# A change to a kernel

A Trainium2 kernel in raw Bass. Each change is traced through the code before it is run; then its result is given, and at the end why.

## The inputs

From the reference program:

~~~python
D_MODEL = 2048
BATCH = 1
SEQ = 256
DEPTH = 1
HEAD_DIM = 128
A_HEADS = 8
A_WIDTH = A_HEADS * HEAD_DIM
IDX_HEADS = 16
IDX_DIM = 64
TOPK_MAX = 256
B_HEADS = 4
B_WIDTH = B_HEADS * 2 * HEAD_DIM
Q_BLOCK = 128
ROPE_THETA = 10000.0
NORM_EPS = 1e-6
SUBLN_EPS = 1e-5
SPLIT_SIZES = (
    A_WIDTH, A_WIDTH, A_WIDTH, A_WIDTH,
    IDX_HEADS * IDX_DIM, IDX_DIM, IDX_HEADS,
    B_WIDTH, B_WIDTH, B_WIDTH, B_WIDTH,
    D_MODEL, D_MODEL,
)
IN_COLS = sum(SPLIT_SIZES)
kernel_name = 'hybrid_dsa_diffattn_gated_merge'
_drawn_inputs = setup_inputs
def setup_inputs(seed: int = 0) -> dict:
    key = jax.random.key(seed)
    ks = jax.random.split(key, 16)
    f32 = jnp.float32
    x = jax.random.normal(ks[0], (BATCH, SEQ, D_MODEL), f32)
    positions = jnp.broadcast_to(jnp.arange(SEQ, dtype=jnp.int32), (BATCH, SEQ))
    norm_gain = 1.0 + 0.02 * jax.random.normal(ks[1], (DEPTH, D_MODEL), f32)
    w_in = jax.random.normal(ks[2], (DEPTH, D_MODEL, IN_COLS), f32) * D_MODEL ** -0.5
    a_q_gain = 1.0 + 0.02 * jax.random.normal(ks[3], (DEPTH, HEAD_DIM), f32)
    a_k_gain = 1.0 + 0.02 * jax.random.normal(ks[4], (DEPTH, HEAD_DIM), f32)
    b_q_gain = 1.0 + 0.02 * jax.random.normal(ks[5], (DEPTH, HEAD_DIM), f32)
    b_k_gain = 1.0 + 0.02 * jax.random.normal(ks[6], (DEPTH, HEAD_DIM), f32)
    lambda_q1 = 0.1 * jax.random.normal(ks[7], (DEPTH, HEAD_DIM), f32)
    lambda_k1 = 0.1 * jax.random.normal(ks[8], (DEPTH, HEAD_DIM), f32)
    lambda_q2 = 0.1 * jax.random.normal(ks[9], (DEPTH, HEAD_DIM), f32)
    lambda_k2 = 0.1 * jax.random.normal(ks[10], (DEPTH, HEAD_DIM), f32)
    b_subln_gain = 1.0 + 0.02 * jax.random.normal(ks[11], (DEPTH, 2 * HEAD_DIM), f32)
    w_o_a = jax.random.normal(ks[12], (DEPTH, A_WIDTH, D_MODEL), f32) * A_WIDTH ** -0.5
    w_o_b = jax.random.normal(ks[13], (DEPTH, B_WIDTH, D_MODEL), f32) * B_WIDTH ** -0.5
    w_out = jax.random.normal(ks[14], (DEPTH, D_MODEL, D_MODEL), f32) * D_MODEL ** -0.5
    return {'x': x, 'positions': positions, 'norm_gain': norm_gain, 'w_in': w_in,
            'a_q_gain': a_q_gain, 'a_k_gain': a_k_gain, 'b_q_gain': b_q_gain, 'b_k_gain': b_k_gain,
            'lambda_q1': lambda_q1, 'lambda_k1': lambda_k1, 'lambda_q2': lambda_q2, 'lambda_k2': lambda_k2,
            'b_subln_gain': b_subln_gain, 'w_o_a': w_o_a, 'w_o_b': w_o_b, 'w_out': w_out}
def setup_inputs(seed=0):
    import zlib
    import numpy as np
    out = dict(_drawn_inputs(seed))
    spreads = {}
    factors = {'norm_gain': 4.18,
     'a_q_gain': 8.0,
     'a_k_gain': 8.0,
     'b_q_gain': 8.0,
     'b_k_gain': 8.0,
     'lambda_k1': 57.728,
     'lambda_q2': 7.039,
     'lambda_k2': 4.773,
     'b_subln_gain': 27.199,
     'lambda_q1': 8.0}
    for name, (base, spread) in spreads.items():
        noise = np.random.default_rng([zlib.crc32(name.encode()), seed]).standard_normal(out[name].shape)
        drawn = base * np.exp(spread * noise) if base else spread * noise
        out[name] = __import__('jax').numpy.asarray(drawn.astype(out[name].dtype))
    for name, factor in factors.items():
        out[name] = (out[name] * factor).astype(out[name].dtype)
    return out
~~~

## The kernel

This version passes the check below. Parts that the changes do not touch are left out, as marked.

~~~python
from contextlib import ExitStack
import concourse.bass as bass
from concourse import mybir
from concourse.alu_op_type import AluOpType as ALU
ACT = mybir.ActivationFunctionType
F32 = mybir.dt.float32
F32R = mybir.dt.float32r
I32 = mybir.dt.int32
P = 128
D = 2048
S = 256
LAST_PIECES = ((0, slice(0, 512)), (1, slice(0, 256)), (1, slice(256, 512)))
RT = S // P
KT = D // P
HD = 128
IDX_HEADS, IDX_DIM = 16, 64
TOPK = S // 4
A_HEADS, B_HEADS = 8, 4
NORM_EPS, SUBLN_EPS = 1e-6, 1e-5
LAMBDA_INIT = 0.2
SCALE = HD ** -0.5
IDX_SCALE = IDX_HEADS ** -0.5 * IDX_DIM ** -0.5
CW = 512
BLOCK = 32
# ... lines 25 to 31 stand in the diff
WARM_UP = 9
KIWI = IDX_DIM + IDX_HEADS
IDX_W = (384, 384, 256 + KIWI)
IDX_BLOCKS = tuple(w // P for w in IDX_W)
A_W = A_HEADS * HD
COL = {}
_at = 0
for _name, _width in (("qa", A_W), ("ka", A_W), ("va", A_W), ("ga", A_W), ("qi", A_W), ("kiwi", KIWI),
                      ("qb", A_W), ("kb", A_W), ("vb", A_W), ("gb", A_W), ("ma", D), ("mb", D)):
    COL[_name] = _at
    _at += _width
IN_COLS = _at
C_QK, C_V, C_G, C_M = 3, 11, 15, 19
# ... lines 45 to 50 left out
U_A = U_TOPK + CK
U_B = U_A + 4 * A_HEADS
# ... lines 53 to 63 left out
PACKED = 2
FIRST_UNITS = tuple((c, i) for i in range(CK) for c in range(PACKED))
FIRST_END = 2 * CK - 1
assert IDX_W[0] == IDX_W[1]
def chunk_end(c):
    return FIRST_END if isinstance(c, int) and c == 0 else c * CK + CK
# ... lines 70 to 77 stand in the diff
    at = (c - C_INDEX) % 2 * CK + i
    h = at - 1 if at <= 4 else at // 2 + 1 if at % 2 == 0 else None
    if at == 0 or h is None or h >= 8:
        return None
    return (c - C_INDEX) // 2 * 8 + h
def index_homes(c, h):
    h = h % 8
    wide = (chunk_bank(c + 1), chunk_bank(c + 1) + 1, 4, 5)[h // 4 * 2 + h % 2]
    return (6 + h % 2, h // 2 * P), (wide, h // 2 % 2 * S)
def chunk_bank(c):
    return 6 if c == PACKED else 2 * ((c + 1) % 2)
def build_layer(nc, x, x_columns, positions, w_in, a_q_gain, a_k_gain, b_q_gain, b_k_gain,
# ... lines 90 to 92 left out
    with ExitStack() as ctx:
        place = [-(-nc.sbuf_base // 64) * 64]
        def sb(name, shape, dt=F32, at=None):
            size = 4
            for n in shape[1:]:
                size *= n
            offset = place[0] if at is None else at
            if at is None:
                place[0] += -(-size // 64) * 64
                assert place[0] <= nc.sbuf_usable_end, (name, place[0])
            return nc.alloc_sbuf_tensor_at(name, shape, dt, offset=offset)
        def sem(name):
            return ctx.enter_context(nc.semaphore(name))
        raw = sb("raw", [P, RING, 2, CW])
        hi = sb("hi", [P, RING, 2, CW], F32R)
        lo = sb("lo", [P, RING, 2, CW], F32R)
        hT_hi = sb("hT_hi", [P, KT, S], F32R)
        hT_lo_flat = sb("hT_lo", [P, KT * LO_W + P // 2], F32R)
        hT_lo = hT_lo_flat[:, 0:KT * LO_W].rearrange("p (k n) -> p k n", n=LO_W)
        def lo_rows(k, r):
            return hT_lo[:, k, r * LO_STEP:r * LO_STEP + P]
        def packed_rows(k):
            return hT_lo[:, k, P // 2:P // 2 + P]
# ... lines 116 to 122 stand in the diff
        v_at = place[0]
        v = sb("v", [P, RT, 2 * A_W])
        v_r = sb("v_r", [P, RT, 2 * A_W], F32R, at=v_at)
        g_at = place[0]
        g = sb("g", [P, RT, 2 * A_W])
        g_r = sb("g_r", [P, RT, 2 * A_W], F32R, at=g_at)
        m_at = place[0]
        m = sb("m", [P, RT, 2 * D])
        m_r = sb("m_r", [P, RT, 2 * D], F32R, at=m_at)
        xt = sb("xt", [P, X_FRONT + KT * S], at=m_at)
        gainT, freq = xt[:, 0:KT], xt[:, KT:X_FRONT]
        K_LO, Q_LO, K_FIRST = slice(0, S), slice(S, S + P), slice(S + P, CW)
        K_LO_0, K_LO_1 = slice(0, P), slice(P, S)
        def of_map(t, part, home):
            return home[:, t % 2, t // 2 * CW + part.start:t // 2 * CW + part.stop]
        def of_four(n, part, home):
            maps = home[:, :, :].rearrange("p r (j s) -> p j r s", s=CW)
            first = {0: 0, 1: 0, 2: 4, 3: 4}[(n - C_QK) // 2] + 2 * ((n - C_QK) % 2)
            return maps[:, first:first + 2, :, part]
# ... lines 142 to 144 left out
        def x_tile(k):
            return xt[:, X_FRONT + k * S:X_FRONT + (k + 1) * S]
        vb_hi = qk_hi[:, 0:8, :].rearrange("p (r b) s -> p r (b s)", r=RT)
        vb_lo = v_r[:, :, A_W:2 * A_W]
        ident_r = sb("ident_r", [P, P], F32R)
        stage_at = place[0]
        stage = sb("stage", [P, RT, CW])
        stage_r = sb("stage_r", [P, RT, CW], F32R, at=stage_at)
        roped_at = place[0]
        roped = sb("roped", [P, RT, CW])
        roped_r = sb("roped_r", [P, RT, CW], F32R, at=roped_at)
        swapped_at = place[0]
        swapped = sb("swapped", [P, RT, CW])
        swapped_r = sb("swapped_r", [P, RT, CW], F32R, at=swapped_at)
        turned_home = nc.dram_tensor("turned", (P, RT * CW), F32, kind="Internal").ap()
        turned_rows = turned_home.rearrange("(q j) (c n) -> c j q n", j=BLOCK, c=P // BLOCK)
        def blocks_of(t):
            return t[:, :, :].rearrange("p r (b c i) -> p c (r b) i", c=P // BLOCK, i=BLOCK)
        landing = v[:, 0, A_W:2 * A_W]
        KEPT = 8 * 16
# ... lines 165 to 171 stand in the diff
        def by_three(t):
            return t.rearrange("p b (q i) -> p b q i", i=BLOCK)
        def columns_of(r):
            return landing.rearrange("p (q r a b i) -> p r a b q i", q=P // BLOCK, r=RT, a=2, i=BLOCK)[:, r]
# ... lines 176 to 179 left out
        def four_blocks(first):
            return qkT[:, first:first + 4, :].rearrange("p b s -> p (b s)")
# ... lines 182 to 189 left out
        QB_COLS = 3 * P
# ... lines 191 to 196 left out
        probsT = [work_flat[2][:, i * QB_COLS:(i + 1) * QB_COLS] for i in range(2)]
# ... lines 198 to 216 left out
        ss_x, ms_x, rstd = small[:, 0:2], small[:, 2:4], small[:, 4:6]
        ss_h, ms_h, r_h = small[:, 8:16], small[:, 16:24], small[:, 24:32]
        lam_s, lam_e, neg_lam = small[:, 32:34], small[:, 34:36], small[:, 36:37]
        max_s, neg_max, sum_p = small[:, 40:44], small[:, 44:48], small[:, 48:52]
        inv_p, mix = small[:, 52:56], small[:, 56:58]
# ... lines 222 to 237 left out
        tab_ci = g[:, 1, 0:128].rearrange("p (r d) -> p r d", r=RT)
        tab_si = g[:, 1, 128:256].rearrange("p (r d) -> p r d", r=RT)
        ps = ctx.enter_context(nc.psum_tensor("ps", [P, 8, CW], F32))
        T0, S0 = 4, 6
# ... lines 242 to 245 left out
        raw_landed = [sem(f"raw_landed_{i}") for i in range(RING)]
# ... lines 247 to 255 left out
        chunk_out, tail_out = sem("chunk_out"), sem("tail_out")
# ... lines 257 to 259 left out
        lam_sums, lam_exps = sem("lam_sums"), sem("lam_exps")
        x_squares, rstd_ready = sem("x_squares"), sem("rstd_ready")
        h_squares, r_h_ready, rope_done = sem("h_squares"), sem("r_h_ready"), sem("rope_done")
        qk_turned, turned_kept, turned_back = sem("qk_turned"), sem("turned_kept"), sem("turned_back")
        qkT_ready, qk_lo_ready = sem("qkT_ready"), sem("qk_lo_ready")
        index_turns, indexT_ready, index_lo_ready = sem("index_turns"), sem("indexT_ready"), sem("index_lo_ready")
        index_kept, index_back = ([sem(f"index_{what}_{n}") for n in range(C_QK)] for what in ("kept", "back"))
        idx_scores, idx_relu, idx_added = sem("idx_scores"), sem("idx_relu"), sem("idx_added")
        scores, neg_max_ready, probs_ready = sem("scores"), sem("neg_max_ready"), sem("probs_ready")
        probsT_psum, probsT_ready, heads_psum, og_ready = (sem("probsT_psum"), sem("probsT_ready"),
                                                           sem("heads_psum"), sem("og_ready"))
# ... lines 271 to 281 left out
        def _(sp):
            def load_x(j):
                at = slice(X_FRONT + X_CUTS[j] * S, X_FRONT + X_CUTS[j + 1] * S)
                sp.dma_start(xt[:, at], x_columns[:, at]).then_inc(x_landed[j], 16)
            def load_x_own(part):
                r, at = part // 2, slice((part % 2) * (D // 2), (part % 2 + 1) * (D // 2))
                sp.dma_start(x_own[:, r, at], x_rows[:, r, at]).then_inc(x_own_landed[r], 16)
# ... lines 289 to 294 left out
            def load(slot, u, weights, k0, col, width=CW):
                if not isinstance(u, int) or u >= RING:
                    sp.wait_ge(lo_ready, u - (RING - 1))
                src = weights[0][k0 * P:(k0 + 2) * P, bass.ds(col, width)].rearrange("(k p) n -> p k n", p=P)
                sp.dma_start(raw[:, slot, :, 0:width], src).then_inc(raw_landed[slot], 16)
            def load_chunk(c, col, width=CW):
                for i in range(CK):
                    load(i % RING, c * CK + i, w_in, 2 * i, col, width)
# ... lines 303 to 310 left out
            for u in range(EARLY, 2 * CK):
# ... lines 312 to 314 left out
                load(u % RING, u, w_in, 2 * i, COL["qi"] + c * IDX_W[0], IDX_W[0])
                if u == EARLY + 1:
                    sp.dma_start(pos_i[:, :], positions).then_inc(phases_landed, 16)
                if (c, i) in X_OWN_AFTER:
                    load_x_own(X_OWN_AFTER.index((c, i)))
# ... lines 320 to 322 left out
            for c, col in ((2, COL["qi"] + IDX_W[0] + IDX_W[1]),):
                for i in range(CK):
                    load(i % RING, c * CK + i, w_in, 2 * i, col, IDX_W[c])
                    if (c, i) in X_OWN_AFTER:
# ... lines 327 to 335 stand in the diff
            with sp.Fori(0, 8) as n:
                load_chunk(n + C_M, n * CW + COL["ma"])
            def load_projections(n):
                for b, weights in enumerate((w_o_a, w_o_b)):
                    for i in range(4):
                        load(i, n * 8 + (U_O + 4 * b + i), weights, 2 * i, n * CW)
            load_projections(0)
            sp.wait_ge(split_lo, 16)
            sp.dma_start(g[:, :, :], x_rows).then_inc(res_landed, 16)
            with sp.Fori(1, 4) as n:
                load_projections(n)
            with sp.Fori(0, 4) as n:
                for i in range(CK):
                    load(i % RING, n * CK + (U_W + i), w_out, 2 * i, n * CW)
            for n in range(3):
                sp.wait_ge(tail_out, 8 + n + 1)
                sp.dma_start(out_rows[:, :, n * CW:(n + 1) * CW],
                             g[:, :, n * CW:(n + 1) * CW]).then_inc(out_landed, 16)
            for n, (r, cols) in enumerate(LAST_PIECES):
# ... lines 355 to 357 left out
                sp.wait_ge(tail_out, 11 + n + 1)
                sp.dma_start(out_rows[:, r, at], g[:, r, at]).then_inc(out_landed, 16)
            sp.wait_ge(out_landed, (3 + len(LAST_PIECES)) * 16)
        @block.gpsimd
        def _(pool):
# ... lines 363 to 376 left out
            def mark(ins):
                ins.then_inc(pool_wrote, 1)
                wrote[0] = wrote[0] + 1
            def settle():
                pool.wait_ge(pool_wrote, wrote[0])
# ... lines 382 to 396 left out
            settle()
            for source, part, left in ((ang, TWO_PI_1, red2), (red2, TWO_PI_2, red3), (red3, TWO_PI_3, red4)):
                mark(ts(turns, red1, -part, None, ALU.mult))
                settle()
                mark(tt(left, turns, source, ALU.add))
                settle()
            mark(ts(ang, red4, PI_BELOW, -PI_BELOW, ALU.min, ALU.max))
            settle()
            mark(ts(turns, ang, 0.0, None, ALU.max))
            mark(ts(red1, ang, 0.0, None, ALU.min))
            settle()
            tt(absr, turns, red1, ALU.subtract).then_inc(reduced, 1)
            pool.wait_ge(sin_ready, 2)
            mark(ts(nsin_t, sin_t, -1.0, None, ALU.mult))
            settle()
            rows = [[t[:, r * 64:(r + 1) * 64] for t in (cos_t, nsin_t, sin_t)] for r in range(RT)]
            for r, (c_r, *s_r) in enumerate(rows):
                for b in range(2):
                    half_b = slice(b * 32, b * 32 + 32)
                    nc.gpsimd.tensor_copy(tab_ci[:, r, half_b], c_r[:, 0:64:2]).then_inc(index_tables_ready, 1)
# ... lines 417 to 422 stand in the diff
                    tt(tab_c[:, :, r, half_b], gains[:, :, half_b],
                       c_r.unsqueeze(1).to_broadcast(half_shape), ALU.mult).then_inc(tables_ready, 1)
                    tt(tab_s[:, :, r, half_b], gains[:, :, other],
                       s_r[b].unsqueeze(1).to_broadcast(half_shape), ALU.mult).then_inc(tables_ready, 1)
            ts(sub_gain[:, :], sub_gain[:, :], 1.0 - LAMBDA_INIT, None, ALU.mult).then_inc(tables_ready, 1)
            pool.wait_ge(x_squares, RT)
            root(rstd, ms_x, ss_x, D, RT, NORM_EPS).then_inc(rstd_ready, 1)
            def keep_index(t):
                pool.wait_ge(index_turns, t + 1)
                pool.dma_start(index_home[t], index_turned[t]).then_inc(index_kept[t], 16)
            keep_index(0)
            keep_index(1)
# ... lines 435 to 443 stand in the diff
                        to = index_landing[t][c * BLOCK:(c + 1) * BLOCK, :]
# ... lines 445 to 450 stand in the diff
                    pool.wait_ge(lam_sums, 1)
                else:
                    pool.wait_ge(qk_lo_ready, n)
                for c in range(P // BLOCK):
                    to = landing[c * BLOCK:(c + 1) * BLOCK, :]
                    pool.dma_start(to.rearrange("j (q n) -> j q n", q=P // BLOCK), turned_rows[c]).then_inc(turned_back, 16)
# ... lines 457 to 465 left out
            for h in range(B_HEADS):
# ... lines 467 to 472 left out
                root(r_o, ms_o, ss_o, 2 * HD, RT, SUBLN_EPS).then_inc(r_o_ready, 1)
# ... lines 474 to 480 left out
            for n in range(3):
                pool.wait_ge(merged_turned, n + 1)
                pool.wait_ge(turned_back, 64 * n + 4 * KEPT)
# ... lines 484 to 487 left out
                for c in range(P // BLOCK):
                    to = roped[c * BLOCK:(c + 1) * BLOCK, :, :].rearrange("j r n -> j (r n)")
                    pool.dma_start(to.rearrange("j (q n) -> j q n", q=P // BLOCK), turned_rows[c]).then_inc(turned_back, 16)
        @block.tensor
        def _(pe):
# ... lines 493 to 527 left out
            def w_in_unit(c, i, bank, width=CW):
                if not isinstance(c, int) or c >= 2:
                    if i == 0 and not (isinstance(c, int) and c == PACKED):
                        pe.wait_ge(chunk_out, c - 1)
# ... lines 532 to 553 left out
            def index_scores(c):
                eight = INDEX_CHUNKS.index(c)
                if eight == 0:
                    pe.wait_ge(indexT_ready, C_QK)
                    pe.wait_ge(index_lo_ready, C_QK)
                else:
                    pe.wait_ge(idx_relu, 8)
                pe.wait_ge(chunk_out, c)
# ... lines 562 to 585 left out
            def weighted_values(pT, bank, col, width):
                o = ps[:, bank, :]
                mm(o[:, 0:width], pT[:, 0:P], v[:, 0, col:col + width], start=True, stop=True)
                mm(o[:, width:2 * width], pT[:, P:2 * P], v[:, 0, col:col + width], start=True, stop=False)
                mm(o[:, width:2 * width], pT[:, 2 * P:3 * P], v[:, 1, col:col + width],
                   start=False, stop=True).then_inc(heads_psum, 1)
            def split_values(hi_T, col):
# ... lines 593 to 600 left out
                ins.then_inc(heads_psum, 1)
            for c in range(C_V, C_O):
                for i in range(CK):
# ... lines 604 to 606 left out
                    if c - 1 in INDEX_CHUNKS and i == 0:
                        pe.wait_ge(idx_relu, 8 * INDEX_CHUNKS.index(c - 1) + 4)
                    if U_A <= u < U_B:
                        h, step = divmod(u - U_A, 4)
                        if step == 0:
                            if h < 2:
                                pe.wait_ge(idx_relu, IDX_HEADS)
                                pe.wait_ge(ident_ready, 1)
                                pe.wait_ge(qkT_ready, 8)
# ... lines 616 to 626 stand in the diff
                        h, step = divmod(u - U_B, 8)
                        if step == 0:
                            pe.wait_ge(og_ready, A_HEADS + h)
                            for n in range(2):
                                qk_scores(A_HEADS + 2 * h + n, QB + 2 * h + n, KB + 2 * h + n, S0 + n)
                        if step == 4:
                            pe.wait_ge(mixed, h + 1)
                            transpose_probs(probs_r[0], h)
                        if step == 5:
# ... lines 636 to 638 left out
                            split_values(pT_hi[h % 2], 2 * h * HD)
# ... lines 640 to 644 left out
            def projections(n):
                for branch in range(2):
                    for i in range(4):
                        first = isinstance(n, int)
                        if i == 0 and first:
                            pe.wait_ge(chunk_out, C_O - 1 + branch)
                            pe.wait_ge(split_lo, 8 + 4 * (branch + 1))
                        if i == 0 and not first:
                            pe.wait_ge(tail_out, n * 2 + (branch - 1))
# ... lines 654 to 699 left out
        def _(act):
# ... lines 701 to 721 left out
            def gated_hi(a, r):
                if a == 0 and r == 0:
                    act.wait_ge(heads_psum, A_HEADS + B_HEADS)
# ... lines 725 to 728 left out
            def make_hi(u, slot, turn, width=CW):
                act.wait_ge(raw_landed[slot], turn * 16 + 16)
                if not isinstance(u, int) or u >= RING:
                    act.wait_ge(unit_done, u - (RING - 1))
# ... lines 733 to 736 left out
            def chunk_to(c, dst, func=ACT.Copy, bank=None, width=CW):
# ... lines 738 to 744 left out
                if isinstance(c, int) and c == C_QK - 1:
                    for r in range(RT):
                        ins = activation(kst[:, r, :], ps[:, bank + r, width:width + KIWI], func)
                ins.then_inc(chunk_out, 1)
            def index_chunk(n):
                if n > 0:
                    act.wait_ge(rope_done, n)
                width = IDX_BLOCKS[n] * P
                chunk_to(n, lambda r: stage[:, r, 0:width], width=width)
            def qk_chunk(n, bank):
                act.wait_ge(rope_done, n)
                chunk_to(n, lambda r: stage[:, r, :], bank=bank)
                act.wait_ge(chunk_out, n + 1)
                if n > C_QK:
                    act.wait_ge(turned_kept, 16 * (n - C_QK))
                for r in range(RT):
                    for h in range(4):
                        at = slice(h * HD, (h + 1) * HD)
                        j = 4 * r + h
                        ins = activation(swapped[:, r, at], stage[:, r, at], ACT.Square,
                                         accum_out=ss_h[:, j:j + 1])
# ... lines 766 to 771 stand in the diff
                               ACT.Copy).then_inc(qkT_ready, 1)
                else:
                    for r in range(RT):
                        activation(by_blocks(of_blocks(n, slice(r * P, (r + 1) * P), qk_hi)), columns_of(r), ACT.Copy)
                    activation(by_blocks(of_four(n, K_FIRST, m)), columns_of(0), ACT.Copy).then_inc(qkT_ready, 1)
            def index_T_out(n):
                act.wait_ge(index_back[n], 64)
                first, blocks = QI + sum(IDX_BLOCKS[:n]), IDX_BLOCKS[n]
                activation(by_three(qk_hi[:, first:first + blocks, P:S]), index_columns(n, 1)[:, 0:blocks], ACT.Copy)
                ins = activation(by_three(qkT[:, first:first + blocks, 0:P]), index_columns(n, 0)[:, 0:blocks], ACT.Copy)
# ... lines 782 to 794 left out
            for u in range(1, FIRST_END):
# ... lines 796 to 800 left out
                else:
                    make_hi(u, u % RING, u // RING, IDX_W[0])
            for c in range(1, C_QK + 2):
                for i in range(FIRST_END - RING - CK if c == 1 else 0, CK):
                    if (c, i) == (1, 4):
# ... lines 806 to 831 stand in the diff
                act.wait_ge(neg_max_ready, tile + 1)
                for t, at in enumerate((slice(0, P), slice(P, QB_COLS))):
                    j = 2 * n + t
                    ins = activation(probs[buf][:, at], masked[buf][:, at], ACT.Exp, scale=SCALE,
                                     bias=neg_max[:, j:j + 1], accum_out=sum_p[:, j:j + 1])
                ins.then_inc(probs_ready, 1)
            def probsT_out(head, buf):
                act.wait_ge(probsT_psum, head + 1)
                activation(probsT[buf] if head < A_HEADS else pT_hi[buf], ps[:, T0 + buf, 0:QB_COLS], ACT.Copy).then_inc(probsT_ready, 1)
            for c in range(C_V, C_O):
                for i in range(CK):
                    u = c * CK + i
                    if i == 0:
                        if c == C_V:
                            qk_chunk(c - 1, chunk_bank(c - 1))
                        elif c <= C_G:
                            at = (c - 1 - C_V) * CW
                            chunk_to(c - 1, lambda r: v[:, r, at:at + CW])
                        elif c <= C_M:
                            at = (c - 1 - C_G) * CW
# ... lines 852 to 868 left out
                    if c == U_TOPK // CK and i in (2, 4):
                        at = slice((i - 2) // 2 * CW, i // 2 * CW)
                        act.wait_ge(chunk_out, C_G)
                        activation(vb_hi[:, :, at], v[:, :, A_W:2 * A_W][:, :, at], ACT.Copy).then_inc(vb_hi_ready, 1)
                    if U_A <= u < U_B:
                        h, step = divmod(u - U_A, 4)
# ... lines 875 to 878 left out
                    if U_B <= u < U_OGT:
                        h, step = divmod(u - U_B, 8)
# ... lines 881 to 888 left out
                        if step == 5:
                            act.wait_ge(heads_psum, A_HEADS + h + 1)
# ... lines 891 to 894 left out
                    if u >= U_OGT and i % 2 == 0:
                        n = (u - U_OGT) // 2
                        gated_hi(n // 2, n % 2)
                        if n >= 1 and n <= 6:
                            act.wait_ge(chunk_out, C_M + n)
                            part = m[:, :, (n - 1) * CW:n * CW]
                            activation(part, part, ACT.Sigmoid).then_inc(gates_ready, 1)
                    make_hi_ahead(c, i)
            def merged_hi(n):
                act.wait_ge(turned_back, 64 * n + 4 * KEPT + 64)
# ... lines 905 to 923 left out
        def _(dve):
            tt, stt, ts = nc.vector.tensor_tensor, nc.vector.scalar_tensor_tensor, nc.vector.tensor_scalar
            wrote = [0]
            def mark(ins):
                ins.then_inc(dve_wrote, 1)
                wrote[0] = wrote[0] + 1
            def settle():
                dve.wait_ge(dve_wrote, wrote[0])
# ... lines 932 to 950 left out
            def rope_products(n, width, cos_of, sin_of, rows, cols=CW):
                heads, hw = cols // width, width // 2
                src, cos_out, sin_out = (t[:, :, 0:cols].rearrange("p r (h d) -> p r h d", d=width)
                                         for t in (stage, roped, swapped))
                if 0 in rows and 0 < n < C_QK:
                    dve.wait_ge(index_turns, n)
                if 0 in rows and n > C_QK:
                    dve.wait_ge(turned_kept, 16 * (n - C_QK))
                for r in rows:
                    c_tab = cos_of(r).unsqueeze(1).to_broadcast([P, heads, width])
                    mark(tt(cos_out[:, r], src[:, r], c_tab, ALU.mult))
                    for b in range(2):
                        half_b, other = slice(b * hw, (b + 1) * hw), slice((1 - b) * hw, (2 - b) * hw)
                        s_tab = sin_of(r)[:, half_b].unsqueeze(1).to_broadcast([P, heads, hw])
                        mark(tt(sin_out[:, r, :, half_b], src[:, r, :, other], s_tab, ALU.mult))
            def rope_sum(cols=CW):
                settle()
                tt(roped[:, :, 0:cols], roped[:, :, 0:cols], swapped[:, :, 0:cols], ALU.add).then_inc(rope_done, 1)
            def norm_rope(n, i_tab, step):
                if step == 0:
                    if isinstance(n, int) and n == C_QK:
                        dve.wait_ge(tables_ready, 4 * RT + 1)
                    dve.wait_ge(r_h_ready, n - (C_QK - 1))
                    src = stage[:, :, :].rearrange("p r (h d) -> p (r h) d", d=HD)
                    mark(tt(src, src, r_h.unsqueeze(2).to_broadcast([P, 8, HD]), ALU.mult))
                elif step == 1:
                    settle()
                    rope_products(n, HD, lambda r: tab_c[:, bass.ds(i_tab, 1), r, :].squeeze(1),
                                  lambda r: tab_s[:, bass.ds(i_tab, 1), r, :].squeeze(1), range(RT))
                else:
                    rope_sum()
            def index_rope(n, step):
                if step == 0:
                    dve.wait_ge(index_tables_ready, 4 * RT)
                    dve.wait_ge(chunk_out, n + 1)
                    if n < PACKED:
# ... lines 987 to 993 stand in the diff
            def turned_by_row_tile(n):
                return index_turned[n].rearrange("p (c r b i) -> p r c b i", c=P // BLOCK, r=RT, i=BLOCK)
            def index_turn(n):
                dve.wait_ge(rope_done, n + 1)
# ... lines 998 to 1004 left out
                else:
                    mark(ins)
            def index_key():
                dve.wait_ge(rstd_ready, 1)
                mark(stt(rstd_2, rstd, IDX_SCALE, rstd, ALU.mult, ALU.mult))
                for r in range(RT):
                    own = rstd[:, r:r + 1]
                    mark(stt(k_cos[:, r], kst[:, r, 0:IDX_DIM], own, tab_ci[:, r], ALU.mult, ALU.mult))
                    for b in range(2):
                        half_b, other = slice(b * 32, b * 32 + 32), slice(32 - b * 32, 64 - b * 32)
                        mark(stt(k_swap[:, r, half_b], kst[:, r, other], own, tab_si[:, r, half_b], ALU.mult, ALU.mult))
                settle()
                for r in range(RT):
                    mark(ts(w_idx[:, r, :], kst[:, r, IDX_DIM:KIWI], rstd_2[:, r:r + 1], None, ALU.mult))
                for b in range(2):
                    mark(tt(kr[:, :, b * IDX_DIM:(b + 1) * IDX_DIM], k_cos, k_swap, ALU.add))
                settle()
                for r in range(RT):
                    src = kr[:, r, :].rearrange("p (c i) -> p c i", i=BLOCK)
                    ins = nc.vector.transpose(turned_by_row_tile(C_QK - 1)[:, r, :, IDX_BLOCKS[-1]], src)
                ins.then_inc(index_turns, 1)
            def index_lo_out(n):
# ... lines 1027 to 1034 left out
                ins.then_inc(index_lo_ready, 1)
            def turn(n):
                dve.wait_ge(rope_done, n + 1)
# ... lines 1038 to 1045 left out
            ts(hT_hi[:, 0, :], x_tile(0), gainT[:, 0:1], None, ALU.mult).then_inc(x_hi_first, 1)
# ... lines 1047 to 1054 left out
            for u in range(1, FIRST_END):
                if FIRST_UNITS[u][0] == 0:
                    x_lo(FIRST_UNITS[u][1])
                make_lo(u, u % RING, IDX_W[0])
            for c in range(1, C_QK + 2):
                for i in range(FIRST_END - RING - CK if c == 1 else 0, CK):
                    if c == 4 and i == 4:
                        dve.wait_ge(consts_landed, 9 * 16)
                        mark(tt(lam_prod[:, 0], lams[:, 0], lams[:, 1], ALU.mult))
                        mark(tt(lam_prod[:, 1], lams[:, 2], lams[:, 3], ALU.mult))
# ... lines 1065 to 1079 stand in the diff
                for i in range(CK):
                    if 1 <= i <= 3:
# ... lines 1082 to 1090 stand in the diff
                dve.wait_ge(scores, tile + 1)
                for t, at in enumerate((slice(0, P), slice(P, QB_COLS))):
                    j = 2 * n + t
                    mark(nc.vector.tensor_tensor_reduce(
                        out=masked[buf][:, at], in0=ps[:, bank, at], in1=bias[:, at], scale=1.0, scalar=MARK,
                        op0=ALU.add, op1=ALU.max, accum_out=max_s[:, j:j + 1]))
                settle()
                ts(neg_max[:, 2 * n:2 * n + 2], max_s[:, 2 * n:2 * n + 2], -SCALE, None,
                   ALU.mult).then_inc(neg_max_ready, 1)
            def turn_gated(a):
                dve.wait_ge(og_ready, (8, 8, 10, 12)[a])
                for r in range(RT):
                    src = g[:, r, a * CW:(a + 1) * CW].rearrange("p (b c i) -> p c b i", c=P // BLOCK, i=BLOCK)
                    to = gated_turned[a].rearrange("p (c r n) -> p r c n", c=P // BLOCK, r=RT)[:, r]
                    ins = nc.vector.transpose(to.rearrange("p c (b i) -> p c b i", i=BLOCK), src)
                ins.then_inc(gated_turns, 1)
            def gated_lo(a, r):
# ... lines 1108 to 1113 stand in the diff
                for t, at in enumerate(tiles):
                    mark(nc.vector.max(top8[:, t], score[:, at]))
                settle()
                for t, at in enumerate(tiles):
                    mark(nc.vector.match_replace(score[:, at], top8[:, t], score[:, at], MARK))
            for c in range(C_V, C_O):
                for i in range(CK):
                    u = c * CK + i
                    if c == C_V and 1 <= i <= 3:
                        norm_rope(c - 1, 3, i - 1)
# ... lines 1124 to 1128 left out
                    if h is not None:
# ... lines 1130 to 1132 left out
                        settle()
                        for t, at in enumerate((slice(0, P), slice(P, QB_COLS))):
                            ins = stt(score[:, at], rel[h % 4][:, at], w_idx[:, t, h:h + 1],
                                      (bias_b if h == 0 else score)[:, at], ALU.mult, ALU.add)
                            if t == 0:
                                mark(ins)
# ... lines 1139 to 1142 left out
                    if u == U_A - 1:
                        settle()
                        mark(ts(bias_a[:, :], score[:, :], 0.5 * MARK, NEG, ALU.is_gt, ALU.mult))
                        settle()
                        mark(tt(bias_a[:, :], bias_a[:, :], bias_b[:, :], ALU.add))
                        settle()
                    if U_A <= u < U_B:
                        h, step = divmod(u - U_A, 4)
# ... lines 1151 to 1172 stand in the diff
                            dve.wait_ge(chunk_out, C_M)
                        part = g[:, r, A_W:2 * A_W].rearrange("p (h d) -> p h d", d=2 * HD)
                        mark(tt(part, part, sub_gain[:, :].unsqueeze(1).to_broadcast([P, B_HEADS, 2 * HD]), ALU.mult))
                    if U_B <= u < U_OGT:
                        h, step = divmod(u - U_B, 8)
                        if step == 0:
                            for n in range(2):
                                masked_max(n, S0 + n, bias_b, n, A_HEADS + 2 * h + n)
                        if step == 2:
                            dve.wait_ge(probs_ready, A_HEADS + 2 * h + 2)
                            mark(nc.vector.reciprocal(inv_p, sum_p))
                            if h == 0:
                                dve.wait_ge(lam_exps, 1)
                                mark(stt(neg_lam, lam_e[:, 1:2], -LAMBDA_INIT, lam_e[:, 0:1],
                                         ALU.add, ALU.subtract))
                            settle()
                            mark(stt(mix, sum_p[:, 0:2], neg_lam, inv_p[:, 2:4], ALU.mult, ALU.mult))
                            settle()
                            for t, at in enumerate((slice(0, P), slice(P, QB_COLS))):
                                ins = stt(probs[0][:, at], probs[1][:, at], mix[:, t:t + 1], probs[0][:, at],
                                          ALU.mult, ALU.add)
                            ins.then_inc(mixed, 1)
                        if step == 3:
                            dve.wait_ge(probsT_ready, A_HEADS + h + 1)
                            tt(pT_lo[:, :], ps[:, T0 + h % 2, 0:QB_COLS], pT_hi[h % 2].bitcast(F32),
                               ALU.subtract).then_inc(pT_lo_ready, 1)
                        if step == 6:
# ... lines 1200 to 1202 left out
                            for t in range(RT):
                                at = A_W + h * 2 * HD
                                part = g[:, t, at:at + 2 * HD]
                                ins = stt(part, ps[:, S0, t * 2 * HD:(t + 1) * 2 * HD], f_o[:, t:t + 1], part,
                                          ALU.mult, ALU.mult)
                            ins.then_inc(og_ready, 1)
# ... lines 1209 to 1214 left out
            def add_residual(u, n):
# ... lines 1216 to 1218 left out
                part = g[:, :, n * CW:(n + 1) * CW]
                bank = 2 * (n % 2)
                tt(part, ps[:, bank:bank + 2, :], part, ALU.add).then_inc(tail_out, 1)
            def gate_a(n):
                dve.wait_ge(unit_done, n * 8 + (U_O + 4))
                part = m[:, :, bass.ds(n * CW, CW)]
                tt(part, ps[:, 0:2, :], part, ALU.mult).then_inc(tail_out, 1)
            def gate_b_and_merge(n):
                dve.wait_ge(unit_done, n * 8 + (U_O + 8))
                a_part, b_part = (m[:, :, bass.ds(n * CW + b * D, CW)] for b in range(2))
                tt(b_part, ps[:, 2:4, :], b_part, ALU.mult).then_inc(tail_out, 1)
# ... lines 1230 to 1251 left out
            for n in range(8):
                for i in range(8):
# ... lines 1254 to 1262 left out
                    if n < 4 and i == 4:
                        if n == 0:
                            dve.wait_ge(gates_ready, 6)
                            dve.wait_ge(chunk_out, C_O)
# ... lines 1267 to 1271 left out
            for n, (r, cols) in enumerate(LAST_PIECES):
                if n == 1:
                    dve.wait_ge(unit_done, U_END - 1)
                    part = g[:, 1, 3 * CW:4 * CW]
                    tt(part, ps[:, 3, :], part, ALU.add).then_inc(rest_added, 1)
                    dve.wait_ge(rest_added, 1)
                dve.wait_ge(last_pieces, n + 1)
                part = g[:, r, 3 * CW + cols.start:3 * CW + cols.stop]
                tt(part, ps[:, 2 + r if n == 0 else S0 + n - 1, cols], part, ALU.add).then_inc(tail_out, 1)
# ... lines 1281 to 1304 left out
~~~

## The check

Each version is built for the chip and then run in the instruction-level simulator with its race detector on. The run must end, and the outputs must be finite and agree with the reference within bounds. A version can fail by a data race, a semaphore race, a deadlock, NaN or inf, wrong values, a read of memory that it has not written, or a refusal by the build. The simulator fills memory that was never written with NaN and refuses most reads of bytes that still belong to an earlier tile. The race detector takes semaphore waits and drains, with what follows from them, as order. Queue order serves between TensorE's matmuls and transposes, except in the row-tile case below; on another engine it does not order a compute instruction's write after an earlier compute instruction's read, whatever the distance. It also counts as data races, when nothing orders them, two engines on one PSUM bank and 32-partition quadrant, reads included; two matmuls from different row tiles of one tiling mode into one bank and quadrant; and two Pool instructions in which different Q7 cores both read or both write the same 16 partitions, the cores being counted from each operand's start partition. A wait on an engine's compute instruction covers its earlier compute instructions. Most reads of SBUF or PSUM bytes last written under another tensor's name are refused, padding included.

## Change 1, to the kernel above

~~~diff
--- before.py
+++ after.py
@@ -25,7 +25,7 @@
 X_CUTS = (0, 1, 2, 4, 6, 8, 10, 12, 14, 16)
 X_FRONT = KT + HD // 2
 EARLY = 3
-X_OWN_AFTER = ((2, 1), (2, 3), (2, 5), (2, 7))
+X_OWN_AFTER = ((2, 4), (3, 0), (3, 3), (3, 6))
 LO_STEP, LO_W = P + P // 2, P + P // 2 + P
 CK = 8
 RING = 4
@@ -70,8 +70,11 @@
 def chunk_width(c):
     return IDX_W[c] if c < C_QK else CW
 INDEX_CHUNKS = (C_INDEX, C_INDEX + 2)
-INDEX_OUT = ((1, 7), (2, 3), (3, 0))
-INDEX_ROPE = (2 * CK, 2 * CK + 4, 3 * CK + 1)
+INDEX_OUT = ((1, 7), (2, 4), (3, 3))
+INDEX_ROPE = (2 * CK, 3 * CK, 3 * CK + 4)
+X_SQUARES = ((3, 5), (4, 1))
+FIRST_LATER = 3
+LATE = {C_QK: 3, C_QK + 1: 1}
 def index_head(c, i):
     if not C_INDEX <= c < C_INDEX + 4:
         return None
@@ -116,7 +119,7 @@
         qk_at = place[0]
         qkT = sb("qkT", [P, 5 * 8, S])
         qk_hi = sb("qk_hi", [P, 5 * 8, S], F32R, at=qk_at)
-        x_own = sb("x_own", [P, RT, D], at=qk_at + 4 * 24 * S)
+        x_own = sb("x_own", [P, RT, D], at=qk_at)
         ogT_hi = sb("ogT_hi", [P, KT, S], F32R, at=qk_at)
         ogT_lo = sb("ogT_lo", [P, KT, S], F32R, at=qk_at + 4 * KT * S)
         QI, QA, KA, QB, KB = 0, 8, 16, 24, 32
@@ -165,7 +168,7 @@
         index_home = nc.dram_tensor("index", (C_QK, P, RT * 3 * P), F32, kind="Internal").ap()
         def three_blocks(first):
             return qkT[:, first:first + 3, :].rearrange("p b s -> p (b s)")
-        index_turned = [three_blocks(at) for at in (16, 19, 12)]
+        index_turned = [three_blocks(at) for at in (16, 19, 24)]
         index_landing = [three_blocks(at) for at in (32, 35, 27)]
         def index_columns(n, r):
             return index_landing[n].rearrange("p (q r b i) -> p r b q i", q=P // BLOCK, r=RT, i=BLOCK)[:, r]
@@ -327,9 +330,14 @@
                         load_x_own(X_OWN_AFTER.index((c, i)))
                     for to, row in rows[i:i + 1] if c == 2 and i < CK - 1 else rows[i:] if c == 2 else ():
                         sp.dma_start(to, row[0].partition_broadcast(P)).then_inc(consts_landed, 16)
-            with sp.Fori(0, 2) as branch:
-                with sp.Fori(0, 4) as n:
-                    load_chunk(C_QK + branch * 4 + n, branch * COL["qb"] + n * CW)
+            for i in range(CK):
+                load(i % RING, C_QK * CK + i, w_in, 2 * i, 0)
+                if (C_QK, i) in X_OWN_AFTER:
+                    load_x_own(X_OWN_AFTER.index((C_QK, i)))
+            with sp.Fori(1, 4) as n:
+                load_chunk(n + C_QK, n * CW)
+            with sp.Fori(0, 4) as n:
+                load_chunk(n + (C_QK + 4), n * CW + COL["qb"])
             for c, name in ((C_V, "va"), (C_V + 2, "vb"), (C_G, "ga"), (C_G + 2, "gb")):
                 with sp.Fori(0, 2) as n:
                     load_chunk(n + c, n * CW + COL[name])
@@ -417,6 +425,7 @@
                     nc.gpsimd.tensor_copy(tab_si[:, r, half_b], s_r[b][:, 0:64:2]).then_inc(index_tables_ready, 1)
             half_shape = [P, 4, HD // 2]
             pool.wait_ge(consts_landed, 9 * 16)
+            pool.wait_ge(rope_done, PACKED)
             for r, (c_r, *s_r) in enumerate(rows):
                 for b in range(2):
                     half_b, other = slice(b * 64, b * 64 + 64), slice(64 - b * 64, 128 - b * 64)
@@ -435,9 +444,10 @@
             for n in range(8):
                 pool.wait_ge(h_squares, n + 1)
                 root(r_h, ms_h, ss_h, HD, 8, NORM_EPS).then_inc(r_h_ready, 1)
-                if n == 1:
+                if n == 2:
                     keep_index(2)
-                for t in range(C_QK if n == 1 else 0):
+                if 1 <= n <= C_QK:
+                    t = n - 1
                     pool.wait_ge(index_kept[t], 16)
                     index_rows = index_home[t].rearrange("(q j) (c n) -> c j q n", j=BLOCK, c=P // BLOCK)
                     for c in range(P // BLOCK):
@@ -445,6 +455,8 @@
                         pool.dma_start(to.rearrange("j (q n) -> j q n", q=P // BLOCK), index_rows[c]
                                        ).then_inc(index_back[t], 16)
                 pool.wait_ge(qk_turned, n + 1)
+                if n > 0:
+                    pool.wait_ge(turned_back, 64 * n)
                 pool.dma_start(turned_home, swapped[:, :, :].rearrange("p r n -> p (r n)")).then_inc(turned_kept, 16)
                 pool.wait_ge(turned_kept, 16 * n + 16)
                 if n == 0:
@@ -616,11 +628,14 @@
                                 pe.wait_ge(qk_lo_ready, 8)
                             else:
                                 pe.wait_ge(og_ready, h - 1)
+                            if h > 0:
+                                pe.wait_ge(probsT_ready, h)
+                                weighted_values(probsT[(h - 1) % 2], S0 + (h - 1) % 2, (h - 1) * HD, HD)
                             qk_scores(h, QA + h, KA + h, S0 + h % 2)
                         if step == 2:
                             pe.wait_ge(probs_ready, h + 1)
                             transpose_probs(probs_r[h % 2], h)
-                        if step == 3:
+                        if step == 3 and h == A_HEADS - 1:
                             pe.wait_ge(probsT_ready, h + 1)
                             weighted_values(probsT[h % 2], S0 + h % 2, h * HD, HD)
                     if U_B <= u < U_OGT:
@@ -766,6 +781,8 @@
                 ins.then_inc(h_squares, 1)
             def qkT_out(n):
                 act.wait_ge(turned_back, 64 * (n - C_QK) + 64)
+                if n == C_QK + 4:
+                    act.wait_ge(index_lo_ready, C_QK)
                 if (n - C_QK) // 2 % 2 == 0:
                     activation(by_blocks(of_blocks(n, slice(P, S), qk_hi)), columns_of(1), ACT.Copy)
                     activation(by_blocks(of_blocks(n, slice(0, P), qkT)), columns_of(0),
@@ -806,26 +823,24 @@
                         act.wait_ge(reduced, 1)
                         activation(sin_t, ang, ACT.Sin).then_inc(sin_ready, 1)
                         activation(cos_t, absr, ACT.Sin, scale=-1.0, bias=HALF_PI).then_inc(sin_ready, 1)
-                    if c == C_QK and i in (1, 4):
-                        r = i // 4
+                    if (c, i) in X_SQUARES:
+                        r = X_SQUARES.index((c, i))
                         act.wait_ge(x_own_landed[r], 2 * 16)
-                        act.wait_ge(x_squares, r)
-                        junk = qkT[:, 0:8, :].rearrange("p a b -> p (a b)")
-                        activation(junk, x_own[:, r, :], ACT.Square, accum_out=ss_x[:, r:r + 1]).then_inc(x_squares, 1)
+                        activation(x_own[:, r, :], x_own[:, r, :], ACT.Square,
+                                   accum_out=ss_x[:, r:r + 1]).then_inc(x_squares, 1)
                     if (c, i) in INDEX_OUT:
                         index_chunk(INDEX_OUT.index((c, i)))
-                    if (c, i) == (C_QK + 1, 0):
+                    if (c, i) == (C_QK + 1, FIRST_LATER):
                         act.wait_ge(rstd_ready, 1)
-                    if c > C_QK and i == 0:
                         qk_chunk(c - 1, chunk_bank(c - 1))
                     make_hi_ahead(c, i)
             for c in range(C_QK + 2, C_V):
                 for i in range(CK):
                     if i == 0:
                         qk_chunk(c - 1, chunk_bank(c - 1))
-                    if i == 2:
+                    if i == 2 + LATE.get(c - 2, 0):
                         qkT_out(c - 2)
-                    if c == C_QK + 3 and 3 <= i <= 5:
+                    if c == C_QK + 5 and 3 <= i <= 5:
                         index_T_out(i - 3)
                     make_hi_ahead(c, i)
             def exps(tile, buf, n):
@@ -987,7 +1002,8 @@
                         upper = stage[P // 2:P, 0, 0:IDX_BLOCKS[n] * P]
                         mark(tt(upper, upper, swapped[P // 2:P, 0, 0:IDX_BLOCKS[n] * P], ALU.add))
                         settle()
-                    rope_products(n, IDX_DIM, lambda r: tab_ci[:, r, :], lambda r: tab_si[:, r, :], range(RT),
+                if step < RT:
+                    rope_products(n, IDX_DIM, lambda r: tab_ci[:, r, :], lambda r: tab_si[:, r, :], (step,),
                                   IDX_BLOCKS[n] * P)
                 else:
                     rope_sum(IDX_BLOCKS[n] * P)
@@ -1065,15 +1081,13 @@
                         settle()
                         nc.vector.reduce_sum(lam_s, lam_prod, axis=mybir.AxisListType.X).then_inc(lam_sums, 1)
                     for n, at in enumerate(INDEX_ROPE):
-                        if c * CK + i - at in (0, 1):
+                        if c * CK + i - at in (0, 1, 2):
                             index_rope(n, c * CK + i - at)
-                        if c * CK + i - at == 2:
+                        if c * CK + i - at == 3:
                             index_turn(n)
-                    if (c, i) == (C_QK + 1, 6):
-                        index_key()
-                    if c == C_QK + 1 and 1 <= i <= 3:
-                        norm_rope(c - 1, 0, i - 1)
-                    if c == C_QK + 1 and i == 3:
+                    if c == C_QK + 1 and 1 <= i - FIRST_LATER <= 3:
+                        norm_rope(c - 1, 0, i - FIRST_LATER - 1)
+                    if c == C_QK + 1 and i == FIRST_LATER + 3:
                         turn(c - 1)
                     make_lo_ahead(c, i)
             for c in range(C_QK + 2, C_V):
@@ -1082,9 +1096,11 @@
                         norm_rope(c - 1, (c - 1 - C_QK) // 2, i - 1)
                     if i == 3:
                         turn(c - 1)
-                    if i == 4:
+                    if i == 4 + LATE.get(c - 2, 0):
                         qk_lo_out(c - 2)
-                    if c == C_QK + 3 and i >= 5:
+                    if (c, i) == (C_QK + 2, 5):
+                        index_key()
+                    if c == C_QK + 5 and i >= 5:
                         index_lo_out(i - 5)
                     make_lo_ahead(c, i)
             def masked_max(buf, bank, bias, n, tile):
@@ -1108,6 +1124,18 @@
                 dve.wait_ge(split_hi, 9 + 2 * a + r)
                 tt(k_tiles(ogT_lo, a, r), gated_columns(a, r), k_tiles(ogT_hi, a, r).bitcast(F32),
                    ALU.subtract).then_inc(split_lo, 1)
+            def gate_head(h):
+                n = h % 2
+                dve.wait_ge(probs_ready, h + 1)
+                mark(nc.vector.reciprocal(inv_p[:, 2 * n:2 * n + 2], sum_p[:, 2 * n:2 * n + 2]))
+                dve.wait_ge(heads_psum, h + 1)
+                dve.wait_ge(chunk_out, C_G + 2)
+                settle()
+                for t in range(RT):
+                    part = g[:, t, h * HD:(h + 1) * HD]
+                    ins = stt(part, ps[:, S0 + n, t * HD:(t + 1) * HD], inv_p[:, 2 * n + t:2 * n + t + 1],
+                              part, ALU.mult, ALU.mult)
+                ins.then_inc(og_ready, 1)
             def topk_round():
                 tiles = (slice(0, P), slice(P, QB_COLS))
                 settle()
@@ -1151,22 +1179,15 @@
                         n = h % 2
                         if step == 0:
                             masked_max(n, S0 + n, bias_a, n, h)
+                            if h > 0:
+                                gate_head(h - 1)
                         if step == 1 and h < 2:
                             at = slice(h * CW, (h + 1) * CW)
                             dve.wait_ge(vb_hi_ready, h + 1)
                             tt(vb_lo[:, :, at], v[:, :, A_W:2 * A_W][:, :, at], vb_hi[:, :, at].bitcast(F32),
                                ALU.subtract).then_inc(vb_lo_ready, 1)
-                        if step == 3:
-                            dve.wait_ge(probs_ready, h + 1)
-                            mark(nc.vector.reciprocal(inv_p[:, 2 * n:2 * n + 2], sum_p[:, 2 * n:2 * n + 2]))
-                            dve.wait_ge(heads_psum, h + 1)
-                            dve.wait_ge(chunk_out, C_G + 2)
-                            settle()
-                            for t in range(RT):
-                                part = g[:, t, h * HD:(h + 1) * HD]
-                                ins = stt(part, ps[:, S0 + n, t * HD:(t + 1) * HD], inv_p[:, 2 * n + t:2 * n + t + 1],
-                                          part, ALU.mult, ALU.mult)
-                            ins.then_inc(og_ready, 1)
+                        if step == 3 and h == A_HEADS - 1:
+                            gate_head(h)
                     if c == C_M and i in (1, 2):
                         r = i - 1
                         if r == 0:
~~~

### Trace

1. The hunks in order.
 - `X_OWN_AFTER` becomes (2,4),(3,0),(3,3),(3,6), so the `x_own` loads move later.
 - `INDEX_OUT` and `INDEX_ROPE` are shifted. `X_SQUARES`, `FIRST_LATER` and `LATE` are new.
 - `x_own` moves from block 24 to block 0 of the `qkT` bytes.
 - `index_turned[2]` moves from block 12 to block 24.
 - SP unrolls chunk 3 and splits the two branches into two loops.
 - Pool waits `rope_done` 2 before the gain tables. Index landings spread over n = 1..3, and `turned_back` is waited on before `turned_home` is rewritten.
 - PE delays `weighted_values(h-1)` to step 0 of head h, except for the last head.
 - ACT adds an `index_lo_ready` wait, squares `x_own` in place, moves the first `qk_chunk` to (4,3), delays two `qkT_out` calls, and moves `index_T_out` to chunk 8.
 - DVE splits `index_rope` in three, moves `index_key` to (5,5) and `index_lo_out` to chunk 8, and adds `gate_head`.

2. SP loads. `load(i % RING, C_QK * CK + i, w_in, 2 * i, 0)` covers units 24..31 at column 0, which is `qa`. `Fori(1, 4)` loads chunks 4, 5, 6 at columns 512, 1024, 1536 (rest of qa, then ka at 1024). `Fori(0, 4)` loads chunks 7..10 from `COL["qb"]`, and qb and kb are adjacent. These are the former chunks, columns and units. All four `X_OWN_AFTER` entries are visited, (2,4) in the chunk 2 loop and the rest in the unrolled loop.

3. Bytes of `x_own`. 2 × 2048 × 4 = 16384 bytes per partition, and one block is 256 × 4 = 1024 bytes, so it covers blocks 0..15. `index_turned` holds 16..18, 19..21, 24..26. `index_landing` holds 32..34, 35..37, 27..29. None of these overlap. Whether an omitted early scratch alias sits in blocks 0..15 is not printed.

4. Squares. The (3,5) one waits `x_own_landed[0]` at 32, from the loads at (2,4) and (3,0). The (4,1) one waits for those at (3,3) and (3,6), and the last of these follows a unit 30 load that waits `lo_ready` 27. ACT at unit 33 is later than that, so there is no cycle. The junk buffer is gone, so the removed `act.wait_ge(x_squares, r)` guarded a write that no longer exists. The two rows are disjoint.

5. Is the next write into blocks 0..15 ordered after the squares? By the layout constants `qkT_out(3)` goes to QA, blocks 8..11, at (5,5) and waits `turned_back` 64. Pool increments that only after `pool.wait_ge(x_squares, RT)`. `index_T_out` comes still later on ACT and writes blocks 0..7 as `qkT`/`qk_hi`. Stale names are replaced before these blocks serve as index operands.

6. Index stage hand-over. By the first-loop bounds, ACT at unit u is about to make unit u+4.
 - `index_chunk(0)` is at 15, rope 0 at 16,17,18, turn 0 at 19.
 - `index_chunk(1)` at 20 needs `rope_done` 1 from 18. Rope 1 at 24,25,26 needs `chunk_out` 2 from 20.
 - `index_chunk(2)` at 27 needs `rope_done` 2 from 26. Rope 2 is at 28..30, turn 2 at 31.
 - PE's chunk 3 at unit 24 waits `chunk_out` 2 and chunk 4 at 32 waits 3. Both come from earlier ACT units, so nothing closes a ring.

7. Rope split. `if step < RT` runs rows (0,) and then (1,), and step 2 goes to `rope_sum`, whose `settle()` covers both marked sets. The `index_turns` wait stands under `0 in rows`, hence before row 0 writes. Row 1 has no wait of its own, but the row 0 wait precedes it in the same stream. Does `norm_rope(3)` overwrite `roped` while turn 2 reads it? The visible `else: mark(ins)` marks that turn, and step 1 of `norm_rope` settles first.

8. Pool's new wait. `rope_done` 2 arrives from DVE at 26, which needs only the index tables issued earlier by Pool. DVE first waits for `tables_ready` at (4,4). ACT waits `rstd_ready` at (4,3), after giving both squares by (4,1). Pool then needs `index_turns` 2 (unit 27). No cycle.

9. First qk chunks.
 - ACT `qk_chunk(3)` at (4,3) waits `rope_done` 3, from unit 30. PE's chunk 5 waits `chunk_out` 4 at unit 40, after ACT's unit 35.
 - DVE runs `norm_rope(3)` at (4,4..6) and then `turn(3)`. `qk_chunk(4)` at (5,0) needs `rope_done` 4 from (4,6).
 - Pool n = 1 waits `qk_turned` 2 from (5,3), `turned_back` 64, then `qk_lo_ready` 1 from DVE (5,7). That last step is fed by ACT `qkT_out(3)` at (5,5), which needs only pool n = 0.
 - Pool n = 2 needs `qk_lo_ready` 2 from (6,5), fed by `qkT_out(4)` at (6,3), which needs `turned_back` 128 from n = 1. This holds.

10. `turned_back` counts. Each iteration adds 4 × 16 = 64. The pool's own wait at 64·n precedes later increments, so thresholds 64, 128, up to 512 are each met by full DMA groups. The Trainium skill's DMA page warns that overlapping DMAs on one semaphore can satisfy a wait early; the new wait excludes that between iterations. It also orders the rewrite of `turned_home` after its reads.

11. Index landings. `keep_index(2)` at n = 2 waits `index_turns` 3 from `index_key` at (5,5), before `h_squares` 3 at (6,0). `t = n - 1` gives 0, 1, 2, each after its `index_kept`. `index_T_out` at (8,3..5) waits `index_back` 64.

12. Overwrites of the index buffers. KA blocks 16..23 are written by `qkT_out(5)` and `qkT_out(6)`, the first of them after `turned_back` 192, hence after pool's waits on `index_kept[0]` and `[1]`. QB blocks 24..27 are written by `qkT_out(7)` at (9,2). Its `turned_back` 320 follows `index_kept[2]`. `index_lo_ready` 3 covers DVE's reads of landing block 27, from (8,5..7), and those follow ACT's own landing reads if `index_lo_out` waits for the hi copies, which is in omitted lines. KB blocks 32.. come later still.

13. `index_key` at (5,5) reads `kst` and the index tables. `tab_ci` is in `g`, whose chunks begin at 15. The homes of `k_cos`, `k_swap` and `kr` are omitted, so that lifetime stays unseen. It writes the third block of `index_turned[2]`, so all three blocks exist before the DMA.

14. PE heads. At head h step 0: wait `og_ready` h-1, then `probsT_ready` h, values of h-1 into bank 6+(h-1)%2, then scores of h into the other bank. For h = 1 the values go to bank 6 and scores to 7. Head 0's scores in bank 6 were read before `probs_ready`, which PE waited on at step 2. For h = 2, `og_ready` 1 means head 0's values have left bank 6. For h = 7, values of 6 are issued at step 0 and values of 7 at step 3. `heads_psum` reaches 8 in order.

15. DVE heads. `masked_max(h)` then `gate_head(h-1)`, which waits `heads_psum` h. PE issues that without needing this gate: its `og_ready` h-1 comes from `gate_head(h-2)` one head earlier. No deadlock.
 - `probsT`: ACT's rewrite for h+1 waits a transpose that follows values of h-1 on PE.
 - `masked` and `neg_max` of parity n: exps h-2 were covered by `probs_ready` in `gate_head(h-2)`.
 - `sum_p`: the reciprocal of h-2 was settled before `neg_max_ready` of h.

16. Does the reciprocal in `gate_head(h-1)` overwrite `inv_p` under unfinished gate reads of h-3? Queue order is insufficient here. DVE has just waited `scores` h+1, and PE issued those scores after `og_ready` h-1, so gates through h-2 have completed. In the B phase PE waits `og_ready` 8 before scores, which closes it for the full-width reciprocal.

17. Forecast. No printed line leads to a failure. The riskiest access is the relocated `x_own` with its later overwrite by `qkT_out(3)`, closed by `turned_back` following `pool.wait_ge(x_squares, RT)`. Next is landing block 27, closed by `act.wait_ge(index_lo_ready, C_QK)`. The remaining doubt lies in omitted aliases around `index_key` and blocks 0..15. A pass is expected.

Verdict before the run: it passes the check (chance of passing: 76 in 100).

### Result

The version passed the check. It also gave the right result on a Trainium2 chip.

## Why change 1 passed

A near version failed with a data race:

~~~text
RaceCondition: Single-core race (core 0)
WRITE(turned) without proper synchronization with prior op READ(turned) that updates turned_back to 16, but this WRITE only waited on turned_back >= 0. Both are SDMA packets (numbered per (queue, engine) ring, over the whole run, in the order their producers registered them): prior is packets on SWDGE queue 0 (qPoolDynamic) engines 0,1,2,3,4,5,6,7,8,9,10,11,12,13,14,15 (#3 on engine 0); current is packets on SWDGE queue 0 (qPoolDynamic) engines 0,1,2,3,4,5,6,7,8,9,10,11,12,13,14,15 (#11 on engine 0): the two DMAs spray these bytes over their engines differently (or the simulator does not know  [cut]
[cut]
~~~

From that version to this one:

~~~diff
--- before.py
+++ after.py
@@ -456,4 +456,6 @@
                                        ).then_inc(index_back[t], 16)
                 pool.wait_ge(qk_turned, n + 1)
+                if n > 0:
+                    pool.wait_ge(turned_back, 64 * n)
                 pool.dma_start(turned_home, swapped[:, :, :].rearrange("p r n -> p (r n)")).then_inc(turned_kept, 16)
                 pool.wait_ge(turned_kept, 16 * n + 16)
@@ -780,4 +782,6 @@
             def qkT_out(n):
                 act.wait_ge(turned_back, 64 * (n - C_QK) + 64)
+                if n == C_QK + 4:
+                    act.wait_ge(index_lo_ready, C_QK)
                 if (n - C_QK) // 2 % 2 == 0:
                     activation(by_blocks(of_blocks(n, slice(P, S), qk_hi)), columns_of(1), ACT.Copy)
~~~

The place that could most easily have broken is the DRAM buffer `turned_home`. Pool rewrites it once per chunk, while the `turned_rows` DMAs of the previous pass may still be reading it. `pool.wait_ge(qk_turned, n + 1)` alone says nothing about those reads.

Before the change, order likely came indirectly: `qkT_out` stood at `i == 2` and waits `64 * (n - C_QK) + 64`. ACT's later hi part, and the DVE lo part built from it, then precede `turn(c - 1)` at `i == 3`; `make_hi_ahead` and `make_lo_ahead` are left out. `LATE = {C_QK: 3, C_QK + 1: 1}` moves the first two calls to steps 5 and 3, so in those two chunks the turn no longer follows the wait.

`pool.wait_ge(turned_back, 64 * n)` for `n > 0` orders it directly: each pass adds 4 × 16 = 64. The near version lacks that line, and its message names WRITE(turned) after READ(turned) with only `turned_back >= 0` waited. The read that "updates turned_back to 16" places it likely at pass 0 against the write of pass 1.

The other added wait, `act.wait_ge(index_lo_ready, C_QK)`, guards landing block 27; the message does not test it.

The trace in hindsight. Step 10 decided it: the new wait "orders the rewrite of `turned_home` after its reads". It did not say why the wait became necessary, namely that `LATE` moves `qkT_out` behind `turn`; step 17 ranked `x_own` and landing block 27 as riskier, while the near run broke on `turned`.



Steps 3, 6, 7, 12 and 13 rested partly on left-out lines: early scratch aliases, `make_hi_ahead`, the marking of the turn, the waits in `index_lo_out`, and the homes of `k_cos`, `k_swap` and `kr`. The pass settles those doubts for this version in the simulator; the chip run shows only a right result.

To carry over. When a change delays a consumer whose wait also ordered another engine's reuse of a DRAM buffer, as `LATE` does with `qkT_out`, check that the DMA rewriting the buffer still waits for the full completion count of the DMAs that read it.
